# A change to a kernel

A Trainium2 kernel in raw Bass. Each change is traced through the code before it is run; then its result is given, and at the end why.

## The inputs

From the reference program:

~~~python
D_MODEL = 1024
BATCH = 1
SEQ = 256
DEPTH = 1
DEC_BATCH = 8
DEC_SEQ = 1
PAST_LEN = 256
PAGE_SIZE = 128
N_HEADS = 16
N_KV_HEADS = 8
HEAD_DIM = 64
ATT_WIDTH = N_HEADS * HEAD_DIM
KV_WIDTH = N_KV_HEADS * HEAD_DIM
Q_BLOCK = 128
FORGET_BIAS_INIT = 3.0
SSM_EXPAND = 2
D_INNER = SSM_EXPAND * D_MODEL
SSM_HEAD_DIM = 64
SSM_HEADS = D_INNER // SSM_HEAD_DIM
SSM_GROUPS = 4
D_STATE = 128
CONV_WIDTH = 4
CONV_DIM = D_INNER + 2 * SSM_GROUPS * D_STATE
SSD_CHUNK = 128
N_EXPERTS = 16
N_EXPERT_GROUPS = 4
EXPERTS_PER_GROUP = N_EXPERTS // N_EXPERT_GROUPS
TOP_K = 2
D_FF_EXPERT = D_MODEL // 2
IN_SIZES = (ATT_WIDTH, KV_WIDTH, KV_WIDTH, N_HEADS, D_INNER, CONV_DIM, SSM_HEADS, D_MODEL, D_MODEL)
IN_DIM = ATT_WIDTH + 2 * KV_WIDTH + N_HEADS + D_INNER + CONV_DIM + SSM_HEADS + 2 * D_MODEL
EPS = 1e-6
kernel_name = 'fox_ssd_gated_moe_adaln_decode_step'
~~~

The reference program's inputs, by name, type and shape:

~~~text
x_prompt: float32 [1, 256, 1024]
x_sample: float32 [8, 1, 1024]
cache_k: float32 [1, 20, 128, 8, 64]
cache_v: float32 [1, 20, 128, 8, 64]
cache_logf: float32 [1, 20, 128, 16]
state_ssm: float32 [1, 8, 32, 64, 128]
state_conv: float32 [1, 8, 3, 3072]
page_table: int32 [8, 2]
c_prompt: float32 [1, 1024]
c_sample: float32 [8, 1024]
w_mod: float32 [1, 1024, 6144]
b_mod: float32 [1, 6144]
g_norm1: float32 [1, 1024]
g_norm2: float32 [1, 1024]
w_in: float32 [1, 1024, 9264]
b_f: float32 [1, 16]
g_q: float32 [1, 64]
g_k: float32 [1, 64]
conv_w: float32 [1, 4, 3072]
conv_b: float32 [1, 3072]
dt_bias: float32 [1, 32]
a_log: float32 [1, 32]
d_skip: float32 [1, 32]
g_ssm: float32 [1, 2048]
w_pa: float32 [1, 1024, 1024]
w_pb: float32 [1, 2048, 1024]
w_o: float32 [1, 1024, 1024]
w_router: float32 [1024, 16]
b_router: float32 [16]
w_gate: float32 [1, 16, 1024, 512]
w_up: float32 [1, 16, 1024, 512]
w_down: float32 [1, 16, 512, 1024]
~~~

## The kernel

This version passes the check below. Parts that the changes do not touch are left out, as marked.

~~~python
import concourse.bass as bass
from concourse import mybir
from contextlib import ExitStack
F32 = mybir.dt.float32
BF16 = mybir.dt.bfloat16
I32 = mybir.dt.int32
ALU = mybir.AluOpType
ACT = mybir.ActivationFunctionType
AX = mybir.AxisListType
D = 1024
NP, NS = 256, 8
T = NP + NS
NC = NS + 1
KD = D // 128
NH, NKV, HD = 16, 8, 64
PAGE, NPG = 128, 2
KVW = NKV * HD
DI, SH, SG, NST = 2048, 32, 4, 128
CD = DI + 2 * SG * NST
NCB = CD // 128
NXB = DI // 128
HB = SH + NH
NE, EPG, NG, FF = 16, 4, 4, 512
EPS = 1e-6
COL_K, COL_V, COL_F = D, D + KVW, D + 2 * KVW
COL_Z = COL_F + NH
COL_X = COL_Z + DI
COL_DT = COL_X + CD
COL_G = COL_DT + SH
IN_DIM = COL_G + 2 * D
TOK = [(0, 128), (128, 128), (256, NS)]
TURN = (0, 2, 4, 6, 1, 3, 5, 7)
SW = 256
SLOT = KD * SW
NSLOT = 6
WW = 512
NBANK = 7
BLK = 64
XW = 3 + NP + 4 * NS
XO = XW - 3
def build(nc, t):
    ctx = ExitStack()
    with ctx:
        def sb(name, shape, dt=F32):
            return ctx.enter_context(nc.sbuf_tensor(name, shape, dt))
        def sem(name):
            return ctx.enter_context(nc.semaphore(name))
        ring = sb("weight_ring", [128, NSLOT * SLOT])
        xT = sb("x_residual", [128, KD, T])
# ... lines 50 to 82 left out
        modT = uf[:, cuts[4]:cuts[5]].rearrange("p (k n) -> p k n", k=6 * KD)
# ... lines 84 to 114 left out
        ARENA = 14848
        ar = sb("arena", [128, ARENA])
        at = [0]
        def part(n):
            o = at[0]
            at[0] += n
            assert at[0] <= ARENA, at[0]
            return ar[:, o:o + n]
# ... lines 123 to 128 left out
        pb = pbT[:, 0:768].rearrange("p (s k) -> p s k", s=2)
# ... lines 130 to 143 left out
        def ktb(i):
            return ktb_lo[:, i % 5] if i % 5 < 2 else ktb_hi[:, i % 5 - 2]
# ... lines 146 to 160 left out
        dskf = sm2[:, 32:32 + SH]
# ... lines 162 to 193 left out
        def rows3(o, n=NE):
            return mr[:, o:o + 3 * n].rearrange("p (a e) -> p a e", a=3)
# ... lines 196 to 205 left out
        rstd = mr[:, 500:503]
        shdiff = mr[:, 504:568].rearrange("p (c b) -> p c b", c=KD)
        shq = mr[:, 568:576]
        sdiag = mr[0:NS, 576:584]
# ... lines 210 to 215 left out
        banks = [ctx.enter_context(nc.psum_tensor(f"bank{i}", [128, 512], F32)) for i in range(8)]
        sbank = banks[7]
        logits = sbank[:, 320:416].rearrange("p (a e) -> p a e", a=3)
        jobs = [("cT",), ("mc", 0), ("mc", 1), ("xt", 0, 0), ("xt", 0, 1), ("mc", 2), ("xt", 1, 0), ("xt", 1, 1), ("mc", 3)]
        jobs += [("xt", 2, 0), ("xt", 2, 1), ("mc", 4), ("mc", 5), ("ssq", 0), ("mc", 6), ("vecs",)]
        jobs += [("mc", 7), ("mt", 0), ("mt", 1), ("fd",)] + [("k", i) for i in range(4)] + [("q", 0), ("ft",), ("q", 1), ("kn", 0)]
        jobs += [("cst", 0), ("cst", 1), ("q", 2)] + [("kb", i) for i in range(4)] + [("q", 3), ("q", 4), ("qn", 0), ("q", 5)]
        jobs += [("qb", i) for i in range(4)] + [("q", 6), ("q", 7), ("v", 0), ("qn", 1), ("v", 1)]
        jobs += [("qb", i) for i in range(4, 8)] + [("v", 2), ("v", 3)]
        jobs += [("kt", a) for a in range(3)] + [("vt", a) for a in range(3)]
        for c in range(8):
            jobs += [("s", c, 0), ("s", c, 1)]
            if c and c % 2 == 0:
                jobs += [("modt", 1 + c // 2)]
            jobs += [("sc", c, 0), ("sc", c, 1), ("xbc", 3 * c), ("sk", c, 0), ("sk", c, 1),
                     ("xbc", 3 * c + 1), ("pt", c, 0), ("pt", c, 1), ("xbc", 3 * c + 2), ("ss", c), ("o2", c)]
            if c == 7:
                jobs += [("sm",), ("mod", 5), ("ct", 0), ("sp",), ("modt", 5)]
            elif c % 2:
                jobs += [("mod", 2 + c // 2)]
        jobs += [("so", 0), ("ct", 1), ("sx", 0)] + [("z", i) for i in range(4)] + [("so", 1)] + [("bt", a) for a in range(2)]
        jobs += [("bs", 0), ("sx", 1), ("bs", 1)]
        fill = {(0, 1): [("z", 4)], (0, 3): [("z", 5)],
                (0, 5): [("z", 6)], (0, 7): [("z", 7)], (1, 0): [("z", 8), ("zs", 0)],
                (1, 1): [("z", 9)], (1, 2): [("z", 10)], (1, 3): [("z", 11), ("zs", 1)], (1, 4): [("z", 12)],
                (1, 5): [("z", 13), ("zs", 2)], (1, 6): [("z", 14)], (1, 7): [("z", 15), ("zs", 3)]}
        for a in range(2):
            jobs += [("xs", a, g) for g in range(4)]
            if a == 1:
                jobs += [("cx",)]
            jobs += [("cb", a)]
            for b in range(0, 8, 2):
                jobs += [("ab", a, b), ("ab", a, b + 1)]
                for q in range(2):
                    jobs += fill.get((a, b + q), [])
                    if b >= 2:
                        jobs += [("y", a, b + q - 2)]
            jobs += [("y", a, 6), ("y", a, 7)]
        jobs += [("fs", i) for i in range(4)]
        merge = [("g", i) for i in range(16)] + [("pa", i) for i in range(8)]
        for g in range(SG):
            merge.insert(1 + 3 * g, ("yp", g))
        ahead_of = [("g", 0), ("g", 2), ("g", 4), ("g", 7), ("g", 10), ("g", 12), ("g", 14), ("pa", 0)]
        for j in merge:
            if j in ahead_of:
                jobs += [("ssm", ahead_of.index(j))]
            jobs += [j] + ([("ys",)] if j == ("pa", 6) else [])
        jobs += [("yn",), ("sw",)]
        jobs += [("pb", 0), ("sb",)] + [("pb", i) for i in range(1, 4)] + [("shr", i) for i in range(2)] + [("pb", i) for i in range(4, 8)]
        for i in range(8):
            jobs += [("o", i)]
            if i and i % 2 == 0:
                jobs += [("lg", i // 2 - 1)]
        jobs += [("lg", 3), ("lgt",)] + [("hx", a, f) for a in range(3) for f in range(2)] + [("rk",)]
        late = [("yt", a, f) for f in range(2) for a in range(2)] + [("yt", 2, f) for f in range(2)]
        NOBANK = {"mc", "ss", "sm", "ssm", "sc", "lg", "lgt", "zs"}
        bank_of, at_bank = {}, [0] * NBANK
        turned = 5
        for n, j in enumerate([j for j in jobs + late if j[0] not in NOBANK]):
            if j == ("bt", 0):
                turned = 8
            b = (n + turned) % NBANK if j not in late else (5, 6, 4, 0, 1, 2)[late.index(j)]
            at_bank[b] += 1
            bank_of[j] = (b, at_bank[b])
        at_moe = [0] * NBANK
        for j in jobs:
            if j in bank_of:
                at_moe[bank_of[j][0]] += 1
        bank_filled = [sem(f"bank_filled{i}") for i in range(NBANK)]
        bank_read = [sem(f"bank_read{i}") for i in range(NBANK)]
        def slots_of(j):
            k = j[0]
            if k == "mc":
                return [("cond", j[1])]
            if k == "mod":
                return [("mod", 4 * j[1] + i) for i in range(4)]
            if k == "g":
                return [("wide", COL_G + WW * (j[1] // 4), h) for h in range(2)]
# ... lines 294 to 311 left out
        slot_at, slot_count, arrived_at, held_by, before = {}, [0] * NSLOT, {}, {}, {}
# ... lines 313 to 336 left out
        def slot(s):
            r = slot_at[s]
            home = ring[:, r * SLOT:(r + 1) * SLOT] if r < NSLOT else \
                (attT[:].rearrange("p c t -> p (c t)")[:, 0:SLOT] if r == NSLOT else
                 u[:, 12:24, :].rearrange("p c t -> p (c t)")[:, 0:SLOT])
            return home.rearrange("p (k n) -> p k n", k={"cond": 1, "mod": 2, "wide": 4, "pa": 4}.get(s[0], KD))
# ... lines 343 to 347 left out
        head_in = sem("head_vectors_landed")
# ... lines 349 to 404 left out
        shdiff_ready = sem("shift_differences_ready")
# ... lines 406 to 448 left out
        dve_step = sem("dve_step")
# ... lines 450 to 459 left out
        def stepper(eng, own):
            n = {}
            def link(ins, s=own):
                n[s.name] = n.get(s.name, 0) + 1
                ins.then_inc(s, 1)
                eng.wait_ge(s, n[s.name])
            return link
        def filled(eng, j):
            b, n = bank_of[j]
            eng.wait_ge(bank_filled[b], n)
            return banks[b]
        def release(eng, ins, j):
            b, n = bank_of[j]
            ins.then_inc(bank_read[b], 1)
            eng.wait_ge(bank_read[b], n)
        def read_out(eng, j):
            b, n = bank_of[j]
            eng.wait_ge(bank_read[b], n)
# ... lines 478 to 495 left out
        NPAIR = NE // 2
# ... lines 497 to 500 left out
        NMS = len(half)
        def rows_of(s, kind, c):
            w = (512, 512, 1024)[kind]
            if s in quarters:
                return quarters[s][c * w // 1024][:, c * w % 1024:c * w % 1024 + w]
            return half[s][:, c * w:c * w + w]
        def landed_per_use(s):
            return 48 if s // 2 * 2 + 1 in quarters else 32
# ... lines 509 to 511 left out
        def load_no(j, kind, e, h):
            return 4 * turns.index((j, kind)) + 2 * h + e
        def moe_uses(s):
            return len(range(s, 12 * NPAIR, NMS))
        def y_rows(a):
            t0, n = TOK[a]
            return t["y_prompt"].rearrange("o q d -> (o q) d")[t0:t0 + n] if a < 2 else t["y_sample"].rearrange("b o d -> (b o) d")
        def comb_bank(c, last=0):
            return banks[((2, 3, 0, 1, 5, 6, 0, 1), (0, 1, 5, 6, 2, 3, 0, 1), (2, 3, 5, 6, 2, 3, 5, 6))[last][c]]
# ... lines 521 to 523 left out
            def load_small():
                sp.dma_start(wfd[:, :, 0:SH], win[:, :, COL_DT:COL_DT + SH]).then_inc(late_in, 16)
                sp.dma_start(wfd[:, :, SH:HB], win[:, :, COL_F:COL_F + NH]).then_inc(late_in, 16)
            def states_stored(i):
                sp.wait_ge(st_out[i], 16 * len(range(i, NS, 3)))
            def load_half(m):
                (j, kind), h, e, s = turns[m // 4], m // 2 % 2, m % 2, m % NMS
                src = (wg, wu, wdn)[kind][2 * j + e][:, 2048 * h:2048 * h + 2048]
                if s in quarters:
                    for q in range(2):
                        sp.dma_start(quarters[s][q], src[:, 1024 * q:1024 * q + 1024]).then_inc(moe_full[s // 2], 16)
                else:
                    sp.dma_start(half[s], src).then_inc(moe_full[s // 2], 16)
            def load_expert(n):
                for h in range(2):
                    load_half(4 * (n // 2) + 2 * h + n % 2)
            def freed(m, r=0):
                (j, kind), h = turns[m // 4], m // 2 % 2
                if h == 0:
                    sp.wait_ge((gate_half, up_half, down_half)[kind], r * NPAIR + (j + 1))
                else:
                    sp.wait_ge((gate_done, up_done, down_done)[kind],
                               (r * NPAIR + (j + 1)) * 2 if kind == 2 else r * NPAIR + (j + 1))
# ... lines 547 to 590 left out
            def filled_by(job):
                bk, use = bank_of[job]
                sp.wait_ge(bank_filled[bk], use)
# ... lines 594 to 685 left out
            def page(i):
                return pool.value_load(pgs[0:1, bass.ds(i, 1)], min_val=0, max_val=ck.shape[0] - 1)
# ... lines 688 to 738 left out
            def load_state(b):
                if b >= 3:
                    pool.wait_ge(st_out[b % 3], 16 * (b // 3))
                pool.dma_start(sst[b % 3], st_d[b]).then_inc(st_full[b % 3], 16)
# ... lines 743 to 769 left out
            def fetch(r, j):
                pool.wait_ge(idx_ready, r * NPAIR + (j + 1))
                pool.wait_ge(xf_filled, (r * NPAIR + j) * 2 + 1)
                pool.sem_inc(rows_may_move, 1)
                pool.indirect_dma_start(xrow, None, h2_d, bass.IndirectOffsetOnAxis(idx[:, j:j + 1], 0),
                                        bounds_check=T - 1, oob_is_err=False).then_inc(xr_full, 16)
# ... lines 776 to 784 left out
        def _(act):
            link = stepper(act, act_step)
            fn = nc.scalar.activation
            act.dma_start(crow[0:NS, :], t["c_sample"]).then_inc(cond_in, 16)
            act.dma_start(crow[NS:NC, :], t["c_prompt"]).then_inc(cond_in, 16)
            xp = t["x_prompt"].rearrange("o q d -> (o q) d")
            act.dma_start(xin[:, 0, :], xp[0:128, :]).then_inc(x_in, 16)
# ... lines 792 to 801 left out
            for h in range(2):
                act.dma_start(gqk[64 * h:64 * h + 64, 0:1], t["g_q"].rearrange("o d -> d o")).then_inc(head_in, 16)
                act.dma_start(gqk[64 * h:64 * h + 64, 1:2], t["g_k"].rearrange("o d -> d o")).then_inc(head_in, 16)
            act.dma_start(hcol[0:SH, 0:1], t["dt_bias"].rearrange("o d -> d o")).then_inc(head_in, 16)
            act.dma_start(hcol[SH:HB, 0:1], t["b_f"].rearrange("o d -> d o")).then_inc(head_in, 16)
            act.dma_start(hcol[0:SH, 1:2], t["a_log"].rearrange("o d -> d o")).then_inc(head_in, 16)
            act.dma_start(hcol[0:SH, 2:3], t["d_skip"].rearrange("o d -> d o")).then_inc(head_in, 16)
            act.dma_start(brow[:], t["b_router"].rearrange("(o d) -> o d", o=1)).then_inc(head_in, 16)
            def conv_silu(i):
                act.wait_ge(conv_ready, i + 1)
                if i == 12:
                    act.wait_ge(o_k, 48)
                link(fn(u[:, i, 0:NP], cacc[:, i % 2, 0:NP], ACT.Silu))
                link(fn(u[:, i, NP:T], cacc[:, i % 2, NP + 3:XO:4], ACT.Silu), u_ready)
# ... lines 816 to 821 left out
            for j in jobs:
# ... lines 823 to 832 left out
                elif k == "mc":
                    if j[1] == KD - 1:
                        act.wait_ge(cond_used, KD)
                        for h in range(2):
                            fn(condrow[:, 256 * h:256 * h + 256], sbank[:, 256 * h:256 * h + 256], ACT.Copy).then_inc(cond_rows, 1)
                elif k == "mt":
                    act.wait_ge(gsc_ready, j[1] + 1)
# ... lines 840 to 846 left out
                elif k == "fd":
                    read_out(act, j)
                    link(fn(fdw[:, 0, :], fd[:], ACT.Abs))
                    act.wait_ge(head_in, 16 * 9)
                    link(fn(hcol[0:SH, 1:2], hcol[0:SH, 1:2], ACT.Exp))
                    link(fn(fdw[:, 0, :], fdw[:, 0, :], ACT.Exp, scale=-1.0), fd_exp)
# ... lines 853 to 884 left out
                elif k == "s":
                    p = j[2]
                    act.wait_ge(s_max, 2 * j[1] + p + 1)
                    for q, (lo, hi) in enumerate(((0, 128), (128, 384))):
                        link(fn(pb[:, p, lo:hi], pb[:, p, lo:hi], ACT.Exp, bias=sm2[:, 4 * p + q:4 * p + q + 1],
                                accum_out=sm2[:, 4 * p + 2 + q:4 * p + 3 + q]), s_exp if q else act_step)
                elif k == "pt":
# ... lines 892 to 899 left out
                    release(act, fn(xa[:, i % 2, 3 + NP + 3:XW:4], ps[:, NP:T], ACT.Copy), j)
                    if i:
                        conv_silu(i - 1)
                elif k == "sk":
                    b, q = j[1], j[2]
                    release(act, fn(ktb(b)[:, :, 128 * q:128 * q + 128],
                                    ps.rearrange("p (m k) -> p m k", m=4), ACT.Copy), j)
                elif k == "sp":
                    for q in range(NPG):
                        link(fn(psT[:, q, 0:128], ps[:, 128 * q:128 * q + 128], ACT.Copy))
                    release(act, fn(pn[0:NS, 0:128], ps[0:NS, 256:384], ACT.Copy), j)
                elif k == "so":
                    if j[1] == 0:
                        act.dma_start(dskf, t["d_skip"].to_broadcast([128, SH])).then_inc(head_in, 16)
                    act.wait_ge(o_k, 48)
                    release(act, fn(otok[:], ps[:], ACT.Copy), j)
                elif k == "ct":
                    to_s = t["conv_sample"].rearrange("o b w (c p) -> (o b w c) p", p=128)
                    to_p = t["conv_prompt"].rearrange("o b w (c p) -> (o b w c) p", p=128)
                    if j[1] == 0:
                        release(act, fn(ctok[0], ps[:], ACT.Copy), j)
                        act.dma_start(to_s[0:512].rearrange("(r p) c -> p r c", p=128),
                                      ctok[0].rearrange("p (r c) -> p r c", c=128)).then_inc(o_tail, 16)
                    else:
                        fn(ctok[1][0:64, 0:128], ps[0:64, 0:128], ACT.Copy)
                        release(act, fn(ctok[1][0:72, 128:256], ps[0:72, 128:256], ACT.Copy), j)
                        act.dma_start(to_s[512:576], ctok[1][0:64, 0:128]).then_inc(o_tail, 16)
                        act.dma_start(to_p, ctok[1][0:72, 128:256]).then_inc(o_tail, 16)
                elif k == "bs":
                    release(act, fn(wdf[0:NS, 512 * j[1]:512 * j[1] + 512], ps[0:NS, :], ACT.Copy), j)
                    if j[1]:
                        rows = wdf[0:NS, 0:2 * SG * NST].rearrange("b (k g n) -> b k g n", k=2, g=SG)
                        for q in range(2):
                            act.dma_start(bc_d.rearrange("g (b k n) -> b k g n", b=NS, k=2)[:, q], rows[:, q]).then_inc(bs_out, 16)
                        act.wait_ge(u_ready, NCB)
                        act.dma_start(sx_d.rearrange("(c p) b -> p c b", p=128), u[:, 0:NXB, NP:T]).then_inc(bs_out, 16)
                        act.wait_ge(fd_sp, 1)
                        act.dma_start(se_d, ex[:]).then_inc(bs_out, 16)
                elif k == "bt":
                    release(act, fn(btok[:, j[1], :], ps[:], ACT.Copy), j)
                elif k == "cx":
                    release(act, fn(cbx, ps.rearrange("p (g k) -> p g k", g=SG), ACT.Copy), j)
                elif k == "ab":
                    a, b = j[1], j[2]
                    if a == 1:
                        filled(act, j)
                        if b >= 3:
                            filled(act, ("y", 1, b - 3))
                        link(fn(ce[:, b % 3, :], banks[bank_of[j][0]][:], ACT.Exp), et_ready)
                    read_out(act, j)
                    link(fn(wd[:, b % 3, :], wd[:, b % 3, :], ACT.Exp), seg_exp)
# ... lines 951 to 997 left out
                elif k == "o":
# ... lines 999 to 1004 left out
                    act.wait_ge(x_new, i + 1)
                    fn(hT[:, i, 0:NP], xT[:, i, 0:NP], ACT.Copy, scale=gsc[:, i, NS:NC]).then_inc(xgp_ready, 1)
                    act.wait_ge(xs_new, i + 1)
                    if i >= 4:
                        act.wait_ge(lg_done, (i - 4) // 2 + 1)
                    fn(sqr[:, i % 4, :], xT[:, i, :], ACT.Square).then_inc(sq2_ready, 1)
                elif k == "hx":
                    a, f, (t0, n) = j[1], j[2], TOK[j[1]]
# ... lines 1013 to 1017 left out
                elif k == "lgt":
                    act.wait_ge(lg_done, 4)
                    fn(lgs, sbank[:, 0:T], ACT.Copy).then_inc(lgs_ready, 1)
                    act.wait_ge(lgt_done, 1)
                    fn(rw[0][:, 0:2], logits[:, 0:2, NE], ACT.Sqrt, bias=epsc[:], scale=1.0 / D)
# ... lines 1023 to 1028 left out
            def gathered(it, h):
                act.wait_ge(xf_filled, it * 2 + (h + 2))
                for q in range(4):
                    c = 4 * h + q
                    ins = fn(xg[:, c, :], banks[5 + h][:, 128 * q:128 * q + 128], ACT.Identity, bias=shq[:, c:c + 1])
                ins.then_inc(xf_read, 1)
            def put_out(r, j):
                it = r * NPAIR + j
                for q in range(2):
                    act.wait_ge(down_done, it * 2 + (q + 1))
                    if j == NPAIR - 1:
                        fn(last_out[:, 512 * q:512 * q + 512], banks[2 + q][:], ACT.Copy).then_inc(out_ready, 1)
                        continue
                    n = r * (2 * NPAIR - 2) + 2 * j
                    fn(out_parts[0][:, 512 * q:512 * q + 512], banks[2 + q][:], ACT.Copy, scale=wsl[:, j:j + 1])\
                        .then_inc(out_ready, 1)
                    act.wait_ge(rest_ready, n + (q + 1))
                    fn(out_parts[1][:, 512 * q:512 * q + 512], gact, ACT.Copy).then_inc(middle_ready, 1)
            def pair(r, j):
# ... lines 1048 to 1050 left out
                if j:
                    act.wait_ge(parts_ready, r * (2 * NPAIR - 2) + 2 * j)
                fn(gact, banks[0][:], ACT.Silu).then_inc(silu_ready, 1)
                if j + 1 < NPAIR:
                    for h in range(2):
                        gathered(it + 1, h)
                act.wait_ge(actT_done, it + 1)
                fn(aT.rearrange("p k s -> p (k s)"), banks[4][:], ACT.Copy).then_inc(actT_ready, 1)
                put_out(r, j)
            def round_of(r):
                for h in range(2):
                    gathered(r * NPAIR, h)
                for j in range(NPAIR):
                    pair(r, j)
            def finish():
                for j in late[0::2]:
                    ps, (a, f), n = filled(act, j), j[1:], TOK[j[1]][1]
                    release(act, fn(yout[0:n, a, 512 * f:512 * f + 512], ps[0:n, :], ACT.Copy), j)
                    act.dma_start(y_rows(a)[:, 512 * f:512 * f + 512], yout[0:n, a, 512 * f:512 * f + 512]).then_inc(o_y, 16)
# ... lines 1070 to 1081 left out
        def _(dve):
# ... lines 1083 to 1086 left out
            def gain(o, gv):
                return v.scalar_tensor_tensor(gsc[:], modT[:, o:o + KD, :], 1.0,
                                              vec[:, gv:gv + KD].unsqueeze(2).to_broadcast([128, KD, NC]),
                                              ALU.add, ALU.mult)
            def modulated(h):
                def both(x):
                    return x.rearrange("p (x y) n -> p x y n", x=2)[:, :, 2 * h:2 * h + 2, :]
# ... lines 1094 to 1105 left out
            def weigh(a, b):
                dve.wait_ge(seg_exp, 8 * a + b + 1)
                w3 = wd[:, b % 3, :].rearrange("p (h k) -> p h k", h=4)
                link(v.tensor_tensor(w3, w3, cbm[:, b // 2:b // 2 + 1, :].to_broadcast([128, 4, 128]), ALU.mult), w_ready)
            def first_max(src, m, best):
                link(v.tensor_reduce(m, src, AX.X, ALU.max))
                link(v.tensor_tensor(eq, src, m.unsqueeze(2).to_broadcast([128, 3, NE]), ALU.is_equal))
                link(v.tensor_tensor(eq, eq, w16[:].unsqueeze(1).to_broadcast([128, 3, NE]), ALU.mult))
                link(v.tensor_reduce(rw[3], eq, AX.X, ALU.max))
                link(v.tensor_tensor(best, eq, rw[3].unsqueeze(2).to_broadcast([128, 3, NE]), ALU.is_equal))
            def select(r, j, to=sel_bf):
                v.tensor_tensor(to.rearrange("p a (e s) -> p a e s", e=2),
                                iota[:].unsqueeze(1).unsqueeze(1).to_broadcast([128, 3, 2, BLK]),
                                rk1[:, :, 2 * j:2 * j + 2].unsqueeze(3).to_broadcast([128, 3, 2, BLK]),
                                ALU.is_equal).then_inc(sel_ready, 1)
            def route():
                first_max(lg, rw[1], o1)
                link(v.tensor_reduce(og, o1.rearrange("p a (g e) -> p a g e", g=NG), AX.X, ALU.max))
                by_group = [x.rearrange("p a (g e) -> p (a g) e", g=NG) for x in (eq, o1)]
                link(v.tensor_tensor(by_group[0], og.rearrange("p a g -> p (a g)").unsqueeze(2).to_broadcast([128, 3 * NG, EPG]),
                                     by_group[1], ALU.is_equal))
                link(v.scalar_tensor_tensor(lm, eq, -1e30, lg, ALU.mult, ALU.add))
                first_max(lm, rw[2], o2)
                link(v.tensor_tensor(asb[:], o1, o2, ALU.add), asg_ready)
                link(v.tensor_tensor(rw[4], rw[2], rw[1], ALU.subtract), d21_ready)
                link(v.tensor_tensor(eq, o1, o2, ALU.add))
            for j in jobs:
# ... lines 1133 to 1182 left out
                elif k == "fd":
                    ps = filled(dve, j)
                    dve.wait_ge(head_in, 16 * 9)
                    w0, w1, w2 = fdw[:, 0, :], fdw[:, 1, :], fdw[:, 2, :]
                    release(dve, v.tensor_scalar(fd[:], ps[0:HB, 0:T], hcol[:, 0:1], None, ALU.add), j)
# ... lines 1188 to 1229 left out
                elif k in ("kn", "qn"):
                    c0 = 8 if k == "kn" else 4 * j[1]
                    if k == "kn":
                        dve.wait_ge(head_in, 16 * 9)
                    for i in range(4):
                        read_out(dve, (k[0], 4 * j[1] + i))
# ... lines 1236 to 1291 left out
                elif k == "sx":
                    if j[1]:
                        dve.wait_ge(head_in, 16 * 10)
                        for q in range(2):
                            r = slice(64 * q, 64 * q + 64)
# ... lines 1297 to 1315 left out
                elif k == "ab":
                    ps, a, b = filled(dve, j), j[1], j[2]
                    if b > 2 and b % 2:
                        filled(dve, ("y", a, b - 3))
                    if a == 0 and b == 0:
                        dve.wait_ge(bs_out, 64)
                    for i in range(4):
                        h = 4 * b + i
                        if i == 0 and a == 1:
                            dve.wait_ge(et_ready, b + 1)
                        ins = v.tensor_scalar(wd[:, b % 3, 128 * i:128 * i + 128], ps[:, 128 * i:128 * i + 128],
                                              tokc[:, 64 + 32 * a + h:65 + 32 * a + h], 0.0, ALU.subtract, ALU.min)
                    release(dve, ins, j)
                    if b:
                        weigh(a, b - 1)
                elif k == "y":
                    a, b = j[1], j[2]
                    if b == 4:
                        weigh(a, 7)
                    if a == 1 and b == 2:
                        dve.wait_ge(x2_in, 16 * 5)
                        link(v.tensor_tensor(xdt, x2, dq[:, 0:NS].unsqueeze(1).to_broadcast([128, NXB, NS]), ALU.mult), xds_ready)
                    ps = filled(dve, j)
                    for q in range(2):
                        hp, tk = 2 * b + q, slice(128 * a, 128 * a + 128)
                        ins = v.scalar_tensor_tensor(yT[:, hp, tk], u[:, hp, tk], dsk[:, hp:hp + 1],
                                                     ps[:, 128 * q:128 * q + 128], ALU.mult, ALU.add)
                    release(dve, ins, j)
                    if a == 1:
                        dve.wait_ge(z_silu, b // 2 + 1)
                        hp = slice(2 * b, 2 * b + 2)
                        link(v.tensor_tensor(yT[:, hp, 0:NP], yT[:, hp, 0:NP], zb[:, hp, :], ALU.mult), zg_done)
# ... lines 1348 to 1387 left out
                elif k == "yp":
# ... lines 1389 to 1394 left out
                    link(ins, y_ready)
                elif k == "yn":
                    read_out(dve, j)
                    link(v.reciprocal(sm2[:, 32:64], sm2[:, 32:64]))
                    link(v.tensor_tensor(yT[:, :, NP:T], yT[:, :, NP:T],
                                         vec[:, 64:64 + NXB].unsqueeze(2).to_broadcast([128, NXB, NS]), ALU.mult))
                    for g in range(SG):
                        y4 = yT[:, 4 * g:4 * g + 4, NP:T]
                        r4 = sm2[:, 32 + NS * g:40 + NS * g].unsqueeze(1).to_broadcast([128, 4, NS])
                        ins = v.tensor_tensor(y4, y4, r4, ALU.mult)
                    link(ins, y_ready)
                elif k == "pa":
                    ps, i = filled(dve, j), j[1]
                    read_out(dve, ("g", i))
                    release(dve, v.tensor_tensor(gT[:, i, :], gT[:, i, :], ps[:, 0:T], ALU.mult), j)
                elif k == "pb":
                    ps, i = filled(dve, j), j[1]
                    read_out(dve, ("g", 8 + i))
                    release(dve, v.tensor_tensor(gT[:, 8 + i, :], gT[:, 8 + i, :], ps[:, 0:T], ALU.mult), j)
                    link(v.tensor_tensor(gT[:, i, :], gT[:, i, :], gT[:, 8 + i, :], ALU.add), m_ready)
                elif k == "o":
                    ps, i = filled(dve, j), j[1]
                    v.scalar_tensor_tensor(xT[:, i, 0:NP], ps[:, 0:NP], modT[:, 16 + i, NS:NC], xT[:, i, 0:NP],
                                           ALU.mult, ALU.add).then_inc(x_new, 1)
                    release(dve, v.tensor_tensor(sm2[:, 16:24], ps[:, NP:T], modT[:, 16 + i, 0:NS], ALU.mult), j)
                    link(v.tensor_tensor(xT[:, i, NP:T], xT[:, i, NP:T], sm2[:, 16:24], ALU.add), xs_new)
                    v.tensor_tensor(hT[:, i, NP:T], xT[:, i, NP:T], gsc[:, i, 0:NS], ALU.mult).then_inc(xgs_ready, 1)
                elif k == "sw":
                    ps = filled(dve, j)
                    release(dve, v.tensor_copy(shw[0:NC, 1, :], ps[0:NC, 0:NE]), j)
                    link(v.tensor_tensor(shdiff, modT[:, 24:32, 0:NS], modT[:, 24:32, NS:NC].to_broadcast([128, KD, NS]),
                                         ALU.subtract), shdiff_ready)
                    link(v.memset(lg, 0.0))
                    link(gain(32, 56), gsc_ready)
                elif k == "sb":
                    ps = filled(dve, j)
                    release(dve, v.tensor_copy(shw[:, 0, :], ps[:, 0:NE]), j)
                elif k == "lgt":
                    dve.wait_ge(sd_ready, 1)
                    link(v.reciprocal(rstd[:, 0:2], rw[0][:, 0:2]), rstd_ready)
                    link(v.reciprocal(rstd[0:NS, 2:3], rw[0][0:NS, 2:3]), rstd_ready)
                    for a, (t0, n) in enumerate(TOK):
                        ins = v.scalar_tensor_tensor(lg[0:n, a, :], logits[0:n, a, 0:NE], rstd[0:n, a:a + 1],
                                                     shw[0:n, a // 2, :], ALU.mult, ALU.add)
                    link(ins)
                    route()
                elif k == "rk":
                    ps = filled(dve, j)
                    link(v.scalar_tensor_tensor(rk1, ps[:, 0:48].rearrange("p (a e) -> p a e", a=3), 1.0, eq,
# ... lines 1444 to 1447 left out
            def tokens_of(r, j):
                dve.wait_ge(b7_filled, r * NPAIR + (j + 2))
                v.tensor_copy(idf[:, j:j + 1], sbank[:, 0:1])
                v.tensor_scalar(past, sbank[:, 0:1], 0.5, 4096.0, ALU.is_lt, ALU.mult).then_inc(past_ready, 1)
                dve.wait_ge(past_ready, r * (2 * NPAIR) + (2 * j + 1))
                v.tensor_tensor(idf[:, j:j + 1], idf[:, j:j + 1], sbank[:, 1:2], ALU.add).then_inc(past_ready, 1)
                dve.wait_ge(past_ready, r * (2 * NPAIR) + (2 * j + 2))
                v.scalar_tensor_tensor(idx[:, j:j + 1], idf[:, j:j + 1], -1.0, past, ALU.add, ALU.add).then_inc(idx_ready, 1)
            def weights_of(r, j):
                for e in range(2):
                    r0, c0 = BLK * e, 2 + 2 * j + e
                    ins = v.tensor_reduce(wsl[r0:r0 + BLK, j:j + 1], sbank[r0:r0 + BLK, c0:c0 + 2 * NE + 1:NE], AX.X, ALU.add)
                ins.then_inc(b7_read, 1)
            def choice_weights():
                dve.wait_ge(rk_exp, 1)
                link(v.tensor_scalar(rw[6], rw[5], 1.0, None, ALU.add))
                link(v.reciprocal(rw[6], rw[6]))
                link(v.tensor_tensor(rw[7], rw[5], rw[6], ALU.mult))
                link(v.tensor_tensor(cmb, o1, rw[6].unsqueeze(2).to_broadcast([128, 3, NE]), ALU.mult))
                link(v.tensor_tensor(o2, o2, rw[7].unsqueeze(2).to_broadcast([128, 3, NE]), ALU.mult))
                link(v.tensor_tensor(cmb, cmb, o2, ALU.add))
                link(v.tensor_copy(w_parts[0], cmb))
                link(v.tensor_tensor(o2, cmb, w_parts[0], ALU.subtract))
                link(v.tensor_copy(w_parts[1], o2))
                link(v.tensor_tensor(w_parts[2], o2, w_parts[1], ALU.subtract), asg_ready)
            def round_count():
                link(v.tensor_reduce(rw[0][0:1, 0:1], cnt[0:1, :], AX.X, ALU.max))
                link(v.tensor_scalar(thc[0:1, :], thr[:], rw[0][0:1, 0:1], None, ALU.is_lt))
                link(v.tensor_reduce(rw[1][0:1, 0:1], thc[0:1, :], AX.X, ALU.add))
                link(v.tensor_scalar(rounds_sb[:], rw[1][0:1, 0:1], 1.0, None, ALU.add), rk_ready)
            def multiply(it):
                dve.wait_ge(silu_ready, it + 1)
                dve.wait_ge(up_done, it + 1)
                v.tensor_tensor(hact.rearrange("s (k p) -> s p k", k=4), gact.rearrange("s (p k) -> s p k", k=4),
                                banks[1][:].rearrange("s (p k) -> s p k", k=4), ALU.mult).then_inc(act_ready, 1)
            def combined(it, last=0):
                for c in range(KD):
                    dve.wait_ge(comb_filled, it * 8 + (c + 2))
                    v.scalar_tensor_tensor(xT[:, c, 0:NP], comb_bank(c, last)[:, 0:NP], modT[:, 40 + c, NS:NC], xT[:, c, 0:NP],
                                           ALU.mult, ALU.add)
                    v.tensor_tensor(ygs[:, c, :], comb_bank(c, last)[:, NP:T], modT[:, 40 + c, 0:NS], ALU.mult)\
                        .then_inc(comb_read, 1)
                dve.wait_ge(comb_read, it * 8 + 16)
                v.tensor_tensor(xT[:, :, NP:T], xT[:, :, NP:T], ygs, ALU.add).then_inc(samp_added, 1)
            def parts(r, j):
                it, n = r * NPAIR + j, r * (2 * NPAIR - 2) + 2 * j
                for q in range(2):
                    cols = slice(512 * q, 512 * q + 512)
                    dve.wait_ge(out_ready, it * 2 + (q + 1))
                    if q:
                        dve.wait_ge(parts_ready, n + 1)
                    v.scalar_tensor_tensor(gact, banks[2 + q][:], wsl[:, j:j + 1], out_parts[0][:, cols],
                                           ALU.mult, ALU.subtract).then_inc(rest_ready, 1)
                    dve.wait_ge(middle_ready, n + (q + 1))
                    v.tensor_tensor(out_parts[2][:, cols], gact, out_parts[1][:, cols], ALU.subtract).then_inc(parts_ready, 1)
            def round_of(r, first=False):
                select(r, 0)
# ... lines 1505 to 1534 left out
            def finish():
                for j in late[1::2]:
                    ps, (a, f), n = filled(dve, j), j[1:], TOK[j[1]][1]
                    release(dve, v.tensor_copy(yout[0:n, a, 512 * f:512 * f + 512], ps[0:n, :]), j)
# ... lines 1539 to 1550 left out
        def _(pe):
# ... lines 1552 to 1555 left out
            def start(j):
                b, n = bank_of[j]
                if n > 1:
                    pe.wait_ge(bank_read[b], n - 1)
                return banks[b]
            def done(ins, j):
                ins.then_inc(bank_filled[bank_of[j][0]], 1)
            def landed(s):
                pe.wait_ge(slot_full[slot_at[s]], arrived_at[s])
            def flip(out, x):
                k = x.shape[0]
                return tr(out, x, ident[0:k, 0:k])
# ... lines 1568 to 1580 left out
            for j in jobs:
# ... lines 1582 to 1840 left out
                elif k == "sw":
                    pe.wait_ge(router_in, 16)
                    pe.wait_ge(head_in, 16 * 9)
                    for c in range(KD):
                        mm(ps[0:NC, 0:NE], modT[:, 24 + c, :], wr[:, c, :], start=c == 0, stop=False)
# ... lines 1846 to 1849 left out
                elif k == "shr":
                    pe.wait_ge(shdiff_ready, 1)
                    for q in range(4):
                        ins = flip(ps[0:NS, 128 * q:128 * q + 128], shdiff[:, 4 * j[1] + q, :])
# ... lines 1854 to 1893 left out
                elif k == "yp":
                    pe.wait_ge(yp_sq, j[1] + 1)
                    ins = mm(ps[:, 0:NP], onesf[:], u[:, 4 * j[1], 0:NP], start=True, stop=True)
                elif k == "yn":
                    pe.wait_ge(y_sq, 1)
                    ins = mm(ps[:, 0:32], onesf[:], sm2[:, 0:32], start=True, stop=True)
                elif k == "pb":
                    i = j[1]
                    for s in slots_of(j):
                        landed(s)
                    for c in range(NXB):
                        if i == 0 and c == 0:
                            pe.wait_ge(y_ready, SG + 1)
                        w = slot(("pb", i // 2, c // KD))[:, c % KD, 128 * (i % 2):128 * (i % 2) + 128]
                        ins = mm(ps[:, 0:T], w, yT[:, c, :], start=c == 0, stop=c == NXB - 1)
                elif k == "o":
                    i = j[1]
                    s = slots_of(j)[0]
                    landed(s)
                    for c in range(KD):
                        if i == 0:
                            pe.wait_ge(m_ready, c + 1)
                        ins = mm(ps[:, 0:T], slot(s)[:, c, 128 * (i % 2):128 * (i % 2) + 128], gT[:, c, :],
                                 start=c == 0, stop=c == KD - 1)
                elif k == "rk":
                    pe.wait_ge(sd_ready, 2)
                    pe.wait_ge(shdiff_rows, 2)
                    for f in range(2):
                        done(mm(banks[bank_of[("hx", 2, f)][0]][0:NS, :], sdiag, shrow[:, 512 * f:512 * f + 512], start=False,
                                stop=True, skip_group_check=True), ("hx", 2, f))
                    pe.wait_ge(asg_ready, 1)
                    for a in range(4):
                        for b in range(min(a + 1, 3)):
                            n = TOK[b][1]
                            ins = mm(ps[:, NE * a:NE * a + NE], (striu if a == b else onesb)[0:n, :], asb[0:n, b, :],
                                     start=b == 0, stop=b == min(a, 2))
                done(ins, j)
            shifted_at = [bank_of[("hx", 2, f)][0] for f in range(2)]
            assert not {0, 1, 5, 6} & set(shifted_at), shifted_at
            for b in (5, 6):
                pe.wait_ge(bank_read[b], at_moe[b])
            def ids(r, j):
                pe.wait_ge(sel_ready, r * NPAIR + (j + 2))
                pe.wait_ge(b7_read, r * NPAIR + (j + 1))
                for a, (t0, n) in enumerate(TOK):
                    ins = mm(sbank[:, 0:2 + 3 * NE], sel_bf[0:n, a, :], tokw[0:n, a, :], start=a == 0, stop=a == 2)
                ins.then_inc(b7_filled, 1)
            def turn(r, j, h):
                it = r * NPAIR + j
                if h == 0:
# ... lines 1944 to 1949 left out
                for q in range(4):
                    c = 4 * h + q
                    ins = flip(banks[5 + h][:, 128 * q:128 * q + 128], xrow[:, 128 * c:128 * c + 128])
                ins.then_inc(xf_filled, 1)
            def gather():
                pe.wait_ge(xf_read, 2)
                for _ in range(3):
                    mm(banks[5][:, 0:128], xT[:, 0, 0:128], xT[:, 1, 0:128], start=True, stop=True)
                pe.wait_ge(sel_ready, 1)
                for a, (t0, n) in enumerate(TOK):
                    for h in range(2):
                        read_out(pe, ("hx", a, h))
                    for c in range(KD):
                        ins = mm(banks[5 + c // 4][:, 128 * (c % 4):128 * (c % 4) + 128], h2tok[a][0:n, 128 * c:128 * c + 128],
                                 sel[0:n, a, :], start=a == 0 and c % 4 == 0, stop=a == 2, skip_group_check=True)
                        if a == 2 and c % 4 == 3:
                            ins.then_inc(xf_filled, 1)
            def weights(r, j, kind, h):
                ws = []
                for e in range(2):
                    m = load_no(j, kind, e, h)
                    s, use = m % NMS, m // NMS + 1
                    if e == 0:
                        pe.wait_ge(moe_full[s // 2], (r * moe_uses(s) + use) * landed_per_use(s))
                    ws.append([rows_of(s, kind, c) for c in range((4, 4, 2)[kind])])
                return ws
# ... lines 1976 to 1994 left out
            def turn_act(it):
                pe.wait_ge(act_ready, it + 2)
                for q in range(4):
                    ins = flip(banks[4][:, 128 * q:128 * q + 128], hact[:, 128 * q:128 * q + 128])
                ins.then_inc(actT_done, 1)
# ... lines 2000 to 2067 left out
            def finish(n):
                for j in late:
                    a, f, (t0, w) = j[1], j[2], TOK[j[1]]
                    pe.wait_ge(comb_read, n * (8 * NPAIR) + (4 * f + 4))
                    if a == 2:
                        pe.wait_ge(samp_added, n * NPAIR + 1)
                    ps = start(j)
                    for q in range(4):
                        ins = flip(ps[0:w, 128 * q:128 * q + 128], xT[:, 4 * f + q, t0:t0 + w])
                    done(ins, j)
# ... lines 2078 to 2083 left out
OUTS = [("y_prompt", (1, NP, D)), ("y_sample", (NS, 1, D)), ("k_prompt", (1, 1, NP, NKV, HD)),
# ... lines 2085 to 2087 left out
def kernel(**inputs):
# ... lines 2089 to 2093 left out
    for name, x in inputs.items():
        a = np.ascontiguousarray(x)
        arrays["in_" + name] = a
        t[name] = nc.dram_tensor("in_" + name, a.shape, mybir.dt.from_np(a.dtype), kind="ExternalInput").ap()
    for name, shape in OUTS:
        t[name] = nc.dram_tensor("out_" + name, shape, F32, kind="ExternalOutput").ap()
    t["h2_scratch"] = nc.dram_tensor("h2_scratch", (T, D), F32, kind="Internal").ap()
    t["cf_scratch"] = nc.dram_tensor("cf_scratch", (NH, NP), F32, kind="Internal").ap()
    t["sh_scratch"] = nc.dram_tensor("sh_scratch", (1, D), F32, kind="Internal").ap()
    t["bc_scratch"] = nc.dram_tensor("bc_scratch", (SG, NS * 2 * NST), F32, kind="Internal").ap()
    t["sx_scratch"] = nc.dram_tensor("sx_scratch", (DI, NS), F32, kind="Internal").ap()
    t["se_scratch"] = nc.dram_tensor("se_scratch", (SH, 2 * NS + 1), F32, kind="Internal").ap()
# ... lines 2106 to 2109 left out
~~~

## The check

Each version is built for the chip and then run in the instruction-level simulator with its race detector on. The run must end, and the outputs must be finite and agree with the reference within bounds. A version can fail by a data race, a semaphore race, a deadlock, NaN or inf, wrong values, a read of memory that it has not written, or a refusal by the build. The simulator fills memory that was never written with NaN and refuses most reads of bytes that still belong to an earlier tile.

## Change 1, to the kernel above

~~~diff
--- before.py
+++ after.py
@@ -230,12 +230,12 @@
             jobs += [("sc", c, 0), ("sc", c, 1), ("xbc", 3 * c), ("sk", c, 0), ("sk", c, 1),
                      ("xbc", 3 * c + 1), ("pt", c, 0), ("pt", c, 1), ("xbc", 3 * c + 2), ("ss", c), ("o2", c)]
             if c == 7:
-                jobs += [("sm",), ("mod", 5), ("ct", 0), ("sp",), ("modt", 5)]
+                jobs += [("sm",), ("mod", 5), ("sp",), ("modt", 5)]
             elif c % 2:
                 jobs += [("mod", 2 + c // 2)]
-        jobs += [("so", 0), ("ct", 1), ("sx", 0)] + [("z", i) for i in range(4)] + [("so", 1)] + [("bt", a) for a in range(2)]
+        jobs += [("so", 0), ("ct", 0), ("ct", 1), ("sx", 0)] + [("z", i) for i in range(4)] + [("so", 1)] + [("bt", a) for a in range(2)]
         jobs += [("bs", 0), ("sx", 1), ("bs", 1)]
-        fill = {(0, 1): [("z", 4)], (0, 3): [("z", 5)],
+        fill = {(0, 1): [("z", 4)], (0, 2): [("z", 5)],
                 (0, 5): [("z", 6)], (0, 7): [("z", 7)], (1, 0): [("z", 8), ("zs", 0)],
                 (1, 1): [("z", 9)], (1, 2): [("z", 10)], (1, 3): [("z", 11), ("zs", 1)], (1, 4): [("z", 12)],
                 (1, 5): [("z", 13), ("zs", 2)], (1, 6): [("z", 14)], (1, 7): [("z", 15), ("zs", 3)]}
@@ -260,8 +260,8 @@
             if j in ahead_of:
                 jobs += [("ssm", ahead_of.index(j))]
             jobs += [j] + ([("ys",)] if j == ("pa", 6) else [])
-        jobs += [("yn",), ("sw",)]
-        jobs += [("pb", 0), ("sb",)] + [("pb", i) for i in range(1, 4)] + [("shr", i) for i in range(2)] + [("pb", i) for i in range(4, 8)]
+        jobs += [("yn",), ("sw",)] + [("shr", i) for i in range(2)]
+        jobs += [("pb", 0), ("sb",)] + [("pb", i) for i in range(1, 4)] + [("pb", i) for i in range(4, 8)]
         for i in range(8):
             jobs += [("o", i)]
             if i and i % 2 == 0:
@@ -909,8 +909,6 @@
                         link(fn(psT[:, q, 0:128], ps[:, 128 * q:128 * q + 128], ACT.Copy))
                     release(act, fn(pn[0:NS, 0:128], ps[0:NS, 256:384], ACT.Copy), j)
                 elif k == "so":
-                    if j[1] == 0:
-                        act.dma_start(dskf, t["d_skip"].to_broadcast([128, SH])).then_inc(head_in, 16)
                     act.wait_ge(o_k, 48)
                     release(act, fn(otok[:], ps[:], ACT.Copy), j)
                 elif k == "ct":
@@ -920,6 +918,7 @@
                         release(act, fn(ctok[0], ps[:], ACT.Copy), j)
                         act.dma_start(to_s[0:512].rearrange("(r p) c -> p r c", p=128),
                                       ctok[0].rearrange("p (r c) -> p r c", c=128)).then_inc(o_tail, 16)
+                        act.dma_start(dskf, t["d_skip"].to_broadcast([128, SH])).then_inc(head_in, 16)
                     else:
                         fn(ctok[1][0:64, 0:128], ps[0:64, 0:128], ACT.Copy)
                         release(act, fn(ctok[1][0:72, 128:256], ps[0:72, 128:256], ACT.Copy), j)
@@ -1332,7 +1331,7 @@
                     a, b = j[1], j[2]
                     if b == 4:
                         weigh(a, 7)
-                    if a == 1 and b == 2:
+                    if a == 1 and b == 7:
                         dve.wait_ge(x2_in, 16 * 5)
                         link(v.tensor_tensor(xdt, x2, dq[:, 0:NS].unsqueeze(1).to_broadcast([128, NXB, NS]), ALU.mult), xds_ready)
                     ps = filled(dve, j)
@@ -1404,6 +1403,9 @@
                         ins = v.tensor_tensor(y4, y4, r4, ALU.mult)
                     link(ins, y_ready)
                 elif k == "pa":
+                    if j[1] == 0:
+                        link(v.tensor_tensor(shdiff, modT[:, 24:32, 0:NS], modT[:, 24:32, NS:NC].to_broadcast([128, KD, NS]),
+                                             ALU.subtract), shdiff_ready)
                     ps, i = filled(dve, j), j[1]
                     read_out(dve, ("g", i))
                     release(dve, v.tensor_tensor(gT[:, i, :], gT[:, i, :], ps[:, 0:T], ALU.mult), j)
@@ -1422,8 +1424,6 @@
                 elif k == "sw":
                     ps = filled(dve, j)
                     release(dve, v.tensor_copy(shw[0:NC, 1, :], ps[0:NC, 0:NE]), j)
-                    link(v.tensor_tensor(shdiff, modT[:, 24:32, 0:NS], modT[:, 24:32, NS:NC].to_broadcast([128, KD, NS]),
-                                         ALU.subtract), shdiff_ready)
                     link(v.memset(lg, 0.0))
                     link(gain(32, 56), gsc_ready)
                 elif k == "sb":
@@ -1921,6 +1921,8 @@
                     for f in range(2):
                         done(mm(banks[bank_of[("hx", 2, f)][0]][0:NS, :], sdiag, shrow[:, 512 * f:512 * f + 512], start=False,
                                 stop=True, skip_group_check=True), ("hx", 2, f))
+                    for _ in range(4):
+                        mm(ps[:, 128:256], xT[:, 0, 0:128], xT[:, 1, 0:128], start=True, stop=True)
                     pe.wait_ge(asg_ready, 1)
                     for a in range(4):
                         for b in range(min(a + 1, 3)):
@@ -1928,6 +1930,8 @@
                             ins = mm(ps[:, NE * a:NE * a + NE], (striu if a == b else onesb)[0:n, :], asb[0:n, b, :],
                                      start=b == 0, stop=b == min(a, 2))
                 done(ins, j)
+            for _ in range(5):
+                mm(banks[bank_of[("rk",)][0]][:, 128:256], xT[:, 0, 0:128], xT[:, 1, 0:128], start=True, stop=True)
             shifted_at = [bank_of[("hx", 2, f)][0] for f in range(2)]
             assert not {0, 1, 5, 6} & set(shifted_at), shifted_at
             for b in (5, 6):
~~~

### Trace

1. The hunks, in diff order.
- H1: `("ct", 0)` moves from before `("sp",)` to after `("so", 0)`; touches `bank_of` for sp, modt 5, so 0, ct 0.
- H2: `("z", 5)` moves from fill key (0, 3) to (0, 2); banks of z 5 and `("y", 0, 0)`.
- H3: the two `shr` jobs move to just after `("sw",)`; `shdiff_ready`, banks of pb 0–3 and sb.
- H4/H5: the DMA into `dskf` (`head_in` += 16) moves from so 0 to the end of ct 0 on ScalarE.
- H6: the `xdt` product (`x2_in`, `xds_ready`) moves from y(1, 2) to y(1, 7).
- H7/H8: the `shdiff` subtraction moves from sw to pa 0 on VectorE.
- H9: four matmuls into `ps[:, 128:256]` inside rk, before `pe.wait_ge(asg_ready, 1)`.
- H10: five matmuls into `banks[bank_of[("rk",)][0]][:, 128:256]` after `done(ins, j)` of the last job.

2. H1, H2, H3: does the bank rotation shift? `b = (n + turned) % NBANK` depends only on the position among banked jobs. None of ct, z, shr is in `NOBANK`, and each hunk permutes jobs without adding any. H1: positions p..p+3 held ct 0, sp, modt 5, so 0 and now hold sp, modt 5, so 0, ct 0; ct 1 stays at p+4. H3: nine positions after sw... pb 0, sb, pb 1–3, shr 0, shr 1 are seven jobs, permuted within seven positions. All jobs after them, rk and hx included, keep their banks, so `at_moe` and `assert not {0, 1, 5, 6} & set(shifted_at)` evaluate as before. `start(j)` waits `bank_read[b] >= n - 1` from the recomputed `bank_of`, so reuse follows the new order.

3. H2 by hand, a = 0, b = 2. The old order is ab 2, ab 3, y 0, z 5, y 1; the new order is ab 2, ab 3, z 5, y 0, y 1. VectorE's ab 3 runs `filled(dve, ("y", a, b - 3))`, which is y 0, and y 0 now lies behind z 5 on TensorE. Can z 5 wait on ab 3? `start(("z", 5))` waits for the job seven positions back: ab 3, ab 2, z 4, ab 1, ab 0, cb 0, then xs(0, 3). That job precedes ab 3 on every engine, so the bank wait forms no cycle. The z branches and the weight-slot schedule are left out.

4. H4/H5: the tenth `head_in` increment. The prologue issues nine DMAs (2×2 for `gqk`, four for `hcol`, one for `brow`), 144 in total, matching `16 * 9`. The `dskf` DMA makes 160, awaited by `dve.wait_ge(head_in, 16 * 10)` in sx 1. ScalarE itself passes `act.wait_ge(head_in, 16 * 9)` in fd before either position, so the tenth increment cannot help meet that count early. The DMA is now issued one job later, after `release` in so 0 and in ct 0. `dskf` is `sm2[:, 32:64]`; the s jobs use `sm2` columns 0–7, and yn's use of 32:64 follows sx 1 on VectorE. The reader's wait still counts exactly ten DMAs, and ct 0 does not depend on sx 1. The `o_tail` increments keep their number.

5. H6: `xdt` is written five y jobs later. Its consumer waits on `xds_ready` in lines left out. The increment count stays 1, and y(1, 7) precedes `("fs", i)` in `jobs`. No printed waiter between y(1, 2) and y(1, 7) blocks on it.

6. H7/H8: is `shdiff` written from ready data and before its reader? It reads `modT[:, 24:32, ...]`. The modt jobs all come within the c loop, before pa 0; their evacuation is left out. `shdiff` is `mr[:, 504:568]`, disjoint from `rstd` (500:503) and `shq` (568:576). The reader is shr: `pe.wait_ge(shdiff_ready, 1)`, met by the single `link(..., shdiff_ready)`. With H3, shr follows sw on TensorE and pa 0 is far earlier, so the wait is satisfiable. In sw, `link(v.memset(lg, 0.0))` now follows `release`, which waits for the copy to complete.

7. H9: the four matmuls inside rk. Operands are fp32 `[128, 128]` slices of `xT`, and the output is 128 fp32 columns in one bank, all legal. Is the bank free? `ps` for rk comes from `start(j)` in the left-out loop head; the real rk matmuls use the same `ps`, and no printed wait between them concerns the bank. Are the `xT` reads ordered after VectorE's writes in o 0 and o 1? The lg jobs consume `hT` and `sqr`, produced after `act.wait_ge(x_new, i + 1)`, and rk's `pe.wait_ge(sd_ready, 2)` follows; the PE lg branch is left out. Do `start=True` clears damage the ranks? Each group a opens with `start=b == 0` and closes before the next opens: a = 0 writes columns 0:16, a = 1 16:32, a = 2 32:48, a = 3 48:64. All four dummies are issued before them. The Trainium skill, PSUM — Partial Sum Buffer, states that such a clear affects the bits and not the data, and that matmuls complete in program order. The hx(2, f) accumulations sit in other banks, one and two positions back. H9 shows no fault.

8. H10: the five matmuls after the loop. `("rk",)` is the last entry of `jobs`, so `done(ins, j)` increments `bank_filled[b]` on rk's last matmul. Between that line and `for _ in range(5): mm(...)` TensorE has no wait; the printed waits `pe.wait_ge(bank_read[b], at_moe[b])`, for banks 5 and 6, come afterwards. On VectorE, rk runs `ps = filled(dve, j)` and at once `v.scalar_tensor_tensor(rk1, ps[:, 0:48]...)` over 128 partitions. Is that read ordered against the dummies? It waits only for the increment that precedes them, and they wait for nothing that VectorE signals. TensorE therefore writes columns 128:256 of the bank on all four quadrants while VectorE reads columns 0:48 of it. Do disjoint columns save it? The Trainium skill, PSUM — Partial Sum Buffer, says that two engines on one bank and quadrant collide even at different addresses, that the run reports `PSUM_COLLISION`, and that colliding readers mostly get wrong data. The pair is unordered on every schedule.

9. The neighbours of H10. The dummies in `gather` write `banks[5]` only after `pe.wait_ge(xf_read, 2)` and the `bank_read` waits, whereas these carry no such guard. Their `xT` reads also lack a signal of their own, but the next writer, `combined`, waits on `comb_filled`, raised by later matmuls, which complete after them.

10. Weighing. H1 to H9 close on printed waits or rest partly on left-out lines with no printed fault. The one certain fault is in step 8: TensorE writes to rk's PSUM bank with nothing ordering them against VectorE's read of the same bank. The bytes are disjoint, so a detector that went only by address would let it through, and the dummies do not alter the ranks. Since the check counts a PSUM bank conflict as a data race, the forecast is failure by that conflict.

Verdict before the run: it fails with a data race (chance of passing: 8 in 100).

### Result

The version failed with a data race.

~~~text
PsumBankConflict: PSUM bank conflict (core 0): DVE READ(bank5) and the earlier PE WRITE(bank5) both use PSUM bank 5, partitions 0-31, and nothing orders them: the earlier instruction is PE instruction #1797 and engine DVE is only synchronized with PE instructions through #1792.
Prior Instruction I-8711 :  PE Matmult out=[dt.float32@bank5_set+128:[[512, 128], [1, 128]]] in=[dt.float32@x_residual_set+264:[[2112, 128], [1, 128]], dt.float32@x_residual_set:[[2112, 128], [1, 128]]] start_tensor_calc=True stop_tensor_calc=True tile_size=(128, 128) tile_position=(0, 0) 
Current Instruction I-5045 : DVE TensorScalarPtr wait:S[bank_filled5]>=40 out=[dt.float32@conv_tails_set+240:[[648, 128], [1, 48]]] in=[dt.float32@bank5_set:[[512, 128], [1, 48]], 1, dt.float32@conv_tails_set+144:[[648, 128], [1, 48]]] op0=AluOpType.add reverse0=False op1=AluOpType.mult reverse1=False apply_transpose=False is_tensor_scalar_addr=False is_scalar_tensor_tensor=True is_tensor_tensor_scan=False negate_second_output=False  update:S[dve_step]++1
~~~

## Trying a fix

Step 8 found this fault: DVE's READ of bank 5 is the `rk1` read behind `bank_filled5>=40`, and PE #1797 is the last of the five matmuls after `done(ins, j)`, past #1792. A repair can supply the reverse order: TensorE waits for rk's `bank_read` before these writes.

~~~diff
--- before.py
+++ after.py
@@ -1931,4 +1931,5 @@
                                      start=b == 0, stop=b == min(a, 2))
                 done(ins, j)
+            read_out(pe, ("rk",))
             for _ in range(5):
                 mm(banks[bank_of[("rk",)][0]][:, 128:256], xT[:, 0, 0:128], xT[:, 1, 0:128], start=True, stop=True)
~~~

`read_out(pe, ("rk",))` waits for the release of rk's use of bank 5, so the five writes follow the read. VectorE's rk release is likely in the left-out lines after `rk1`; the following wait on `bank_read[5]` needs the same kind of release, so no new deadlock is expected. No count changes. The risk is a release placed before a second reader, or a later fault hidden so far; both weigh little. Chance of passing: 91 in 100.

The patched version passed the check.

The patched version passes: with `read_out(pe, ("rk",))` ahead of them, the five matmuls follow VectorE's release of rk's bank. It was not run on a chip. The patch cures the fault but gives up the overlap of these matmuls with that read. Moving the loop below the wait for banks 5 and 6 would also order it. That the release follows the last read was a guess at left-out lines; no hunk was tested alone.

## Why change 1 failed

The deciding rule is in the message and in the Trainium skill, PSUM — Partial Sum Buffer, which agree: two engines on one bank and quadrant, with nothing to order them, can collide even at disjoint columns. Before the change, `pe.wait_ge(bank_read[b], at_moe[b])` for b = 5 preceded the similar matmuls in `gather`; the added loop stood ahead of it. On a chip (not run) an overlap in time would raise `PSUM_COLLISION` and could corrupt the ranks read into `rk1`.

The trace in hindsight. Step 8 decided it. Step 2 is false in "nine positions after sw": pb 0, sb, pb 1–3 and two shr jobs fill seven. Step 8 never computed rk's bank; the message gives bank 5, which the later `bank_read` wait does cover, too late. Step 10's doubt about an address-only detector is settled: the conflict is reported by bank. Steps 3, 5, 6 and 7 rested on left-out lines (z branches, the `xds_ready` waiter, the modt evacuation, the PE lg branch and loop head). The patched version keeps those hunks, which clears them for the simulator only.

To carry over. For matmuls added after the increment that hands a PSUM bank to a reader, check that they target another bank, write only quadrants of it that the reader does not touch, or stand behind the wait for that reader; disjoint columns in the same bank and quadrant do not separate them.
